# A change to a kernel

A Trainium2 kernel in Tile. Each change is traced through the code before it is run; then its result is given, and at the end why.

## The inputs

From the reference program:

~~~python
D_MODEL = 1024
BATCH = 1
SEQ = 1024
DEPTH = 1
CHUNK = 64
Q_BLOCK = 128
A_HEADS = 8
A_HEAD_DIM = 64
A_WIDTH = A_HEADS * A_HEAD_DIM
IDX_HEADS = 8
IDX_DIM = 64
TOPK_MAX = 256
REL_BUCKETS = 32
REL_MAX_DIST = 128
B_WIDTH = 512
CONV_K = 31
PLE_DIM = 256
EPS = 1e-6
IN_SIZES = (A_WIDTH, A_WIDTH, A_WIDTH, A_WIDTH,
            IDX_HEADS * IDX_DIM, IDX_DIM, IDX_HEADS,
            2 * B_WIDTH, B_WIDTH,
            D_MODEL, D_MODEL)
IN_WIDTH = 4 * A_WIDTH + IDX_HEADS * IDX_DIM + IDX_DIM + IDX_HEADS + 3 * B_WIDTH + 2 * D_MODEL
kernel_name = "hybrid_dsa_conformer_gated_block"
_first_inputs = setup_inputs
_narrow_inputs = setup_inputs
~~~

The reference program's inputs, by name, type and shape:

~~~text
x: float32 [1, 1024, 1024]
p: float32 [1, 1, 1024, 256]
norm_in_g: float32 [1, 1024]
w_in: float32 [1, 1024, 6216]
conv_w: float32 [1, 31, 1, 512]
conv_b: float32 [1, 512]
conv_ln_g: float32 [1, 512]
conv_ln_b: float32 [1, 512]
w_branch_a: float32 [1, 512, 1024]
w_branch_b: float32 [1, 512, 1024]
w_out: float32 [1, 1024, 1024]
ple_norm_g: float32 [1, 1024]
w_ple_gate: float32 [1, 1024, 1024]
w_ple_proj: float32 [1, 256, 1024]
rel_bias: float32 [32, 8]
final_norm_g: float32 [1024]
~~~

## The kernel

This version passes the check below.

~~~python
from contextlib import ExitStack
import concourse.bass as bass
import concourse.tile as tile
from concourse import mybir
from concourse._compat import with_exitstack
from concourse.masks import make_identity
F32 = mybir.dt.float32
F32R = mybir.dt.float32r
BF16 = mybir.dt.bfloat16
I32 = mybir.dt.int32
AF = mybir.ActivationFunctionType
OP = mybir.AluOpType
D = 1024
T = 1024
NK = 8
NH = 8
HD = 64
TOPK = 256
EPS = 1e-6
BIG = float(2.0 ** 100)
SENT = -3.0e38
TINY = float(2.0 ** -120)
ACT_CHAINS = ((2, 3, 4), (5, 6))
DVE_CHAINS = ((7,),)
C_Q, C_K, C_V, C_ZA, C_QI, C_KI = 0, 512, 1024, 1536, 2048, 2560
C_GA, C_GB, C_ZB, C_SA, C_SB = 2632, 3144, 3656, 4168, 5192
@with_exitstack
def hybrid_block(ctx: ExitStack, tc: tile.TileContext, x, p, norm_in_g, w_in, conv_w, conv_b,
                 conv_ln_g, conv_ln_b, w_branch_a, w_branch_b, w_out, ple_norm_g, w_ple_gate,
                 w_ple_proj, rel_bias, final_norm_g, onehot, out):
    nc = tc.nc
    def hp():
        return tc.high_priority(offset=8000)
    class Pool:
        def __init__(self, name, tags, side="left"):
            self.p = tc.alloc_tile_pool(name=name, bufs=1, side=side, reuse_waits="tile")
            self.name = name
            self.tags = {t: (words, bufs) for t, words, bufs in tags}
            self.n = 0
            for t, (words, bufs) in self.tags.items():
                self.p.tile([128, words], F32, tag=t, bufs=bufs, name=f"{name}_{t}_x")
            self.p.seal()
        def __call__(self, t, dt=F32, words=None):
            w, bufs = self.tags[t]
            n = w if words is None else words
            self.n += 1
            return self.p.tile([128, n * 2 if dt == BF16 else n], dt, tag=t, bufs=bufs,
                               name=f"{self.name}_{t}{self.n}")
        def close(self):
            self.p.release()
    pp = tc.alloc_tile_pool(name="ps", bufs=1, space=bass.MemoryType.PSUM)
    psum = pp.tile([128, 4096], F32, name="psum")
    dr = ctx.enter_context(tc.tile_pool(name="dr", bufs=1, space=bass.MemoryType.DRAM))
    def bank(b, n=512):
        return psum[:, b * 512:b * 512 + n]
    def f(ap):
        return ap.bitcast(F32)
    def k3(ap, k):
        return ap.rearrange("p (k t) -> p k t", k=k)
    d_q = dr.tile([NH, 2, HD, T], F32, name="d_q")
    d_kh = dr.tile([512, T], F32, name="d_kh")
    d_kl = dr.tile([512, T], F32, name="d_kl")
    d_za = dr.tile([512, T], F32, name="d_za")
    d_zb = dr.tile([512, T], F32, name="d_zb")
    d_sb = dr.tile([D, T], F32, name="d_sb")
    d_sa = dr.tile([D, T], F32, name="d_sa")
    d_yb = dr.tile([D, T], F32, name="d_yb")
    d_tp = dr.tile([NH, 128, 384], F32, name="d_tp")
    x2d = x.rearrange("b s d -> (b s) d")
    p2d = p.rearrange("l b s d -> (l b s) d")
    out2d = out.rearrange("b s d -> (b s) d")
    CP = Pool("c", [("c", 640, 1), ("k", 8, 1), ("t", 8, 1), ("d", 8, 1)])
    cslab = CP("c")
    cw = [0]
    def const(n):
        o = cw[0]
        cw[0] += n
        return cslab[:, o:o + n]
    ident = const(128)
    make_identity(nc, ident)
    ones = const(128)
    nc.vector.memset(ones, 1.0 / 512.0)
    gcol = const(16)
    ccol = const(4 * 34).rearrange("p (c k) -> p c k", c=4)
    nhalf = const(1)
    nc.vector.memset(nhalf, -0.5)
    rstat = const(8)
    rx = const(8)
    wtok = const(48)
    cnt = const(6)
    sgm = const(6)
    sg = const(6)
    kq = const(6)
    nk = const(6)
    ts = const(6)
    need = const(6)
    kq2 = const(6)
    mx = const(32)
    sm = const(16)
    rs = const(16)
    r2 = const(8)
    r3 = const(8)
    r2b = const(8)
    keep = CP("k").bitcast(I32)[:, 0:6]
    Tt = CP("t").bitcast(I32)[:, 0:6]
    cand = CP("d").bitcast(I32)[:, 0:6]
    WP = Pool("w", [("raw", 1024, 2), ("hi", 1024, 2), ("lo", 1024, 2)])
    SP = Pool("s", [("g", 512, 4)])
    HP = Pool("h", [("h0", 4096, 1), ("h1", 4096, 1), ("l0", 4096, 1), ("l1", 4096, 1)])
    hTh = [k3(HP(f"h{i}", F32R), NK) for i in range(2)]
    hTl = [k3(HP(f"l{i}", F32R), NK) for i in range(2)]
    MP = Pool("m", [("m", 2304, 1)], side="right")
    MK = MP("m", BF16)
    def stage(dt=F32):
        return SP("g", dt)
    XP = Pool("x", [("x", 1024, 8), ("j", 512, 1)], side="right")
    xt = [XP("x") for t in range(8)]
    jk = XP("j", BF16)
    st_g = stage()[:, 0:128]
    nc.sync.dma_start(st_g[0:8], norm_in_g.rearrange("l (k p) -> (l k) p", p=128))
    nc.sync.dma_start(st_g[8:16], ple_norm_g.rearrange("l (k p) -> (l k) p", p=128))
    for t in range(8):
        nc.sync.dma_start(xt[t], x2d[t * 128:(t + 1) * 128, :])
    aux = bank(3)
    nc.tensor.transpose(aux[:, 0:16], st_g[0:16], ident[0:16, 0:16])
    nc.vector.tensor_copy(gcol, aux[:, 0:16])
    bk = 0
    for t in range(8):
        nc.scalar.activation(jk, xt[t], AF.Square, accum_out=rstat[:, t:t + 1])
        nc.gpsimd.tensor_scalar(rx[:, t:t + 1], rstat[:, t:t + 1], 1.0 / D, EPS, OP.mult, OP.add)
        nc.gpsimd.tensor_tensor(rx[:, t:t + 1], rx[:, t:t + 1], nhalf, op=OP.pow)
    for t in range(8):
        nc.vector.tensor_scalar(xt[t], xt[t], rx[:, t:t + 1], None, OP.mult)
        if t % 4 == 3:
            for k in range(NK):
                b = bk % 8
                bk += 1
                for u in range(4):
                    nc.tensor.transpose(bank(b)[:, u * 128:(u + 1) * 128],
                                        xt[t - 3 + u][:, k * 128:(k + 1) * 128], ident)
                h_ = hTh[t // 4][:, k, :]
                l_ = hTl[t // 4][:, k, :]
                with tc.high_priority(offset=16000) if t < 4 else hp():
                    nc.scalar.activation(h_, bank(b), AF.Copy, scale=gcol[:, k:k + 1])
                    nc.vector.scalar_tensor_tensor(l_, bank(b), gcol[:, k:k + 1], f(h_), OP.mult, OP.subtract)
    XP.close()
    def wsrc(ap):
        return ap.rearrange("l (k p) c -> (l p) k c", p=128)
    wpools, wn = [WP], [0]
    def load_w(src, cols, nk_=NK, g=None, pool=None):
        if pool is None:
            wn[0] += 1
            pool = wpools[wn[0] % len(wpools)]
        w = sum(c[1] for c in cols)
        per = min(nk_, 1024 // w)
        his, los = [], []
        for a in range(0, nk_, per):
            raw = k3(pool("raw")[:, 0:per * w], per)
            hi = k3(pool("hi", F32R)[:, 0:per * w], per)
            lo = k3(pool("lo", F32R)[:, 0:per * w], per)
            o = 0
            for c0, n in cols:
                nc.sync.dma_start(raw[:, :, o:o + n], src[:, a:a + per, c0:c0 + n])
                o += n
            with hp():
                if g is None:
                    nc.scalar.copy(hi, raw)
                    nc.gpsimd.tensor_tensor(lo, raw, f(hi), op=OP.subtract)
                else:
                    for k in range(per):
                        gk = g[:, a + k:a + k + 1]
                        nc.scalar.activation(hi[:, k], raw[:, k], AF.Copy, scale=gk)
                        nc.vector.scalar_tensor_tensor(lo[:, k], raw[:, k], gk, f(hi[:, k]), OP.mult, OP.subtract)
            his += [hi[:, k] for k in range(per)]
            los += [lo[:, k] for k in range(per)]
        return his, los
    def cut(w, c0, m):
        return [(w[0][k][:, c0:c0 + m], w[1][k][:, c0:c0 + m]) for k in range(len(w[0]))]
    def hcut(t0, n):
        i, o = t0 // 512, t0 % 512
        return [(hTh[i][:, k, o:o + n], hTl[i][:, k, o:o + n]) for k in range(NK)]
    def mm3(o, Ls, Rs):
        n = len(Ls)
        for k in range(n):
            (lh, ll), (rh, rl) = Ls[k], Rs[k]
            nc.tensor.matmul(o, lh, rh, start=(k == 0), stop=False)
            nc.tensor.matmul(o, lh, rl, start=False, stop=False)
            nc.tensor.matmul(o, ll, rh, start=False, stop=(k == n - 1))
    mmb = [0]
    mbanks = [[0, 1, 2]]
    def mbank(n=512, m=128):
        b = mbanks[0][mmb[0] % len(mbanks[0])]
        mmb[0] += 1
        return psum[0:m, b * 512:b * 512 + n]
    def proj(w, c0, m, n0, n):
        o = mbank(n, m)
        mm3(o, cut(w, c0, m), hcut(n0, n))
        return o
    win = wsrc(w_in)
    WX = Pool("w3", [("raw", 1024, 2), ("hi", 1024, 2), ("lo", 1024, 2)])
    wpools.append(WX)
    UP = Pool("u", [("u", 1054, 9)])
    IP = Pool("i", [("S", 4224, 1), ("j", 512, 1), ("cs", 1024, 1), ("aj", 512, 1), ("gt", 512, 1), ("eq", 512, 1)],
              side="right")
    S = IP("S")
    wT = IP("cs")
    KH = UP("u", F32R, 1024)
    KL = UP("u", F32R, 1024)
    nblk = [128 * (i + 1) for i in range(8)]
    soff = {}
    o_ = 0
    for i in range(2, 8):
        soff[i] = o_
        o_ += nblk[i]
    w = load_w(win, [(C_KI, 72)])
    for hf in range(2):
        t0 = hf * 512
        o = proj(w, 0, 72, t0, 512)
        with hp():
            nc.scalar.copy(KH[0:64, t0:t0 + 512], o[0:64])
            nc.scalar.copy(KH[64:128, t0:t0 + 512], o[0:64])
            nc.vector.tensor_tensor(KL[0:64, t0:t0 + 512], o[0:64], f(KH[0:64, t0:t0 + 512]), op=OP.subtract)
            nc.vector.tensor_tensor(KL[64:128, t0:t0 + 512], o[0:64], f(KH[0:64, t0:t0 + 512]), op=OP.subtract)
            nc.scalar.copy(wT[0:8, t0:t0 + 512], o[64:72])
    for i in range(2, 8):
        nc.tensor.transpose(aux[:, (i - 2) * 8:(i - 1) * 8], wT[0:8, i * 128:(i + 1) * 128], ident[0:8, 0:8])
    nc.vector.tensor_scalar(wtok, aux[:, 0:48], float(HD ** -0.5 * NH ** -0.5), None, OP.mult)
    for m in range(4):
        w = load_w(win, [(C_QI + 128 * m, 128)])
        qs = [UP("u", F32R, 768) for e in range(2)]
        for t0, n in ((256, 256), (512, 512)):
            o = proj(w, 0, 128, t0, n)
            c = slice(t0 - 256, t0 - 256 + n)
            with hp():
                nc.scalar.copy(qs[0][0:64, c], o[0:64])
                nc.scalar.copy(qs[1][64:128, c], o[64:128])
                nc.vector.tensor_tensor(qs[0][64:128, c], o[0:64], f(qs[0][0:64, c]), op=OP.subtract)
                nc.vector.tensor_tensor(qs[1][0:64, c], o[64:128], f(qs[1][64:128, c]), op=OP.subtract)
        for e in range(2):
            h = 2 * m + e
            for i in range(2, 8):
                n = nblk[i]
                b_ = 4 + i % 2 + 2 * (h % 2) if i < 4 else 4 + 2 * ((i + h + 1) % 2)
                d = psum[:, b_ * 512:b_ * 512 + n]
                q_ = qs[e][:, (i - 2) * 128:(i - 1) * 128]
                for c in range(0, n, 512):
                    ce = min(c + 512, n)
                    nc.tensor.matmul(d[:, c:ce], q_, KH[:, c:ce], start=True, stop=False)
                    nc.tensor.matmul(d[:, c:ce], q_, KL[:, c:ce], start=False, stop=True)
                nc.scalar.activation(d, d, AF.Relu)
                s_ = S[:, soff[i]:soff[i] + n]
                wc = wtok[:, (i - 2) * 8 + h:(i - 2) * 8 + h + 1]
                if h == 0:
                    nc.vector.tensor_scalar(s_, d, wc, None, OP.mult)
                else:
                    nc.vector.scalar_tensor_tensor(s_, d, wc, s_, OP.mult, OP.add)
    moff = [64 * i * (i + 1) for i in range(8)]
    junk = IP("j", BF16)
    for i in range(2, 8):
        nc.vector.memset(nk[0:64, i - 2:i - 1], float(nblk[i] - 64 - (TOPK - 1)))
        nc.vector.memset(nk[64:128, i - 2:i - 1], float(nblk[i] - (TOPK - 1)))
    def sblk(i):
        return S[:, soff[i]:soff[i] + nblk[i]]
    def sentinel(i):
        e = soff[i] + nblk[i]
        nc.gpsimd.memset(S[0:64, e - 64:e], SENT)
    for i in range(2, 8):
        sentinel(i)
        nc.vector.tensor_scalar(junk[:, :nblk[i]], sblk(i), 0.0, 0.0, OP.is_ge, OP.add,
                                accum_out=cnt[:, i - 2:i - 1])
    nc.vector.tensor_scalar(sgm, cnt, TOPK - 0.5, None, OP.is_ge)
    nc.vector.tensor_scalar(sg, sgm, 2.0, -1.0, OP.mult, OP.add)
    nc.vector.tensor_scalar(kq, nk, -1.0, float(TOPK), OP.mult, OP.add)
    nc.vector.tensor_tensor(kq, kq, sgm, op=OP.mult)
    nc.vector.tensor_tensor(kq, kq, nk, op=OP.add)
    for i in range(2, 8):
        nc.vector.tensor_scalar(sblk(i), sblk(i), sg[:, i - 2:i - 1], None, OP.mult)
        sentinel(i)
    nc.vector.memset(Tt, 0)
    ajunk = IP("aj", BF16)
    for i in range(2, 7):
        nc.vector.tensor_scalar(kq2[:, i - 2:i - 1], kq[:, i - 2:i - 1], 2.0, -float(nblk[i]), OP.mult, OP.add)
    for bit in range(30, -1, -1):
        for ch in ACT_CHAINS:
            c = slice(ch[0] - 2, ch[-1] - 1)
            nc.vector.tensor_scalar(cand[:, c], Tt[:, c], ((1 << bit) - 1) - (1 << 31), None, OP.bitwise_or)
            for i in ch:
                nc.scalar.activation(ajunk[:, :nblk[i]], sblk(i), AF.Sign, bias=f(cand)[:, i - 2:i - 1],
                                     accum_out=cnt[:, i - 2:i - 1])
            nc.vector.tensor_tensor(keep[:, c], cnt[:, c], kq2[:, c], op=OP.is_ge)
            nc.vector.scalar_tensor_tensor(Tt[:, c], keep[:, c], bit, Tt[:, c], OP.logical_shift_left, OP.bitwise_or)
        for ch in DVE_CHAINS:
            c = slice(ch[0] - 2, ch[-1] - 1)
            nc.vector.tensor_scalar(cand[:, c], Tt[:, c], 1 << bit, None, OP.bitwise_or)
            for i in ch:
                nc.vector.tensor_scalar(junk[:, :nblk[i]], sblk(i), f(cand)[:, i - 2:i - 1], 0.0, OP.is_ge, OP.add,
                                        accum_out=cnt[:, i - 2:i - 1])
            nc.vector.tensor_tensor(keep[:, c], cnt[:, c], kq[:, c], op=OP.is_ge)
            nc.vector.scalar_tensor_tensor(Tt[:, c], keep[:, c], bit, Tt[:, c], OP.logical_shift_left, OP.bitwise_or)
    for ch in ACT_CHAINS:
        c = slice(ch[0] - 2, ch[-1] - 1)
        for i in ch:
            nc.vector.tensor_scalar(junk[:, :nblk[i]], sblk(i), f(Tt)[:, i - 2:i - 1], 0.0, OP.is_ge, OP.add,
                                    accum_out=cnt[:, i - 2:i - 1])
        nc.vector.tensor_tensor(sgm[:, c], cnt[:, c], kq[:, c], op=OP.is_ge)
        nc.vector.tensor_scalar(kq2[:, c], f(Tt)[:, c], 1.0 - 2.0 ** -24, None, OP.mult)
        nc.vector.tensor_tensor(ts[:, c], f(Tt)[:, c], kq2[:, c], op=OP.subtract)
        nc.vector.tensor_tensor(ts[:, c], ts[:, c], sgm[:, c], op=OP.mult)
        nc.vector.tensor_tensor(f(Tt)[:, c], kq2[:, c], ts[:, c], op=OP.add)
        nc.vector.tensor_scalar(sgm[:, c], f(Tt)[:, c], TINY, None, OP.is_gt)
        nc.vector.tensor_tensor(f(Tt)[:, c], f(Tt)[:, c], sgm[:, c], op=OP.mult)
    nc.vector.tensor_tensor(ts, f(Tt), sg, op=OP.mult)
    cs = IP("cs")
    gtm = IP("gt", BF16)
    eqm = IP("eq", BF16)
    for i in range(2, 8):
        n = nblk[i]
        c1 = slice(i - 2, i - 1)
        mk = MK[:, moff[i]:moff[i] + n]
        nc.vector.tensor_scalar(sblk(i), sblk(i), sg[:, c1], None, OP.mult)
        sentinel(i)
        nc.vector.tensor_scalar(gtm[:, :n], sblk(i), ts[:, c1], 0.0, OP.is_gt, OP.add, accum_out=cnt[:, c1])
        nc.vector.tensor_scalar(eqm[:, :n], sblk(i), ts[:, c1], BIG, OP.is_equal, OP.mult)
        nc.vector.tensor_scalar(need[:, c1], cnt[:, c1], -BIG, TOPK * BIG, OP.mult, OP.add)
        nc.vector.tensor_tensor_scan(cs[:, :n], eqm[:, :n], eqm[:, :n], 0.0, OP.add, OP.max)
        nc.vector.scalar_tensor_tensor(eqm[:, :n], cs[:, :n], need[:, c1], eqm[:, :n], OP.is_le, OP.mult)
        nc.vector.scalar_tensor_tensor(mk, gtm[:, :n], BIG, eqm[:, :n], OP.mult, OP.add)
        nc.vector.tensor_scalar(mk, mk, -BIG, None, OP.add)
    for i in range(2):
        nc.gpsimd.memset(MK[:, moff[i]:moff[i] + nblk[i]], 0.0)
        nc.gpsimd.memset(MK[0:64, moff[i] + nblk[i] - 64:moff[i] + nblk[i]], -BIG)
    mbanks[0] = [0, 1, 2, 4, 5]
    U, A = [None] * 4, [None] * 4
    cv = stage()
    nc.sync.dma_start(cv[0:31], conv_w.rearrange("l k o c -> (l k o) c"))
    nc.sync.dma_start(cv[31:32], conv_b)
    nc.sync.dma_start(cv[32:33], conv_ln_g)
    nc.sync.dma_start(cv[33:34], conv_ln_b)
    for c in range(4):
        nc.tensor.transpose(aux[:, 34 * c:34 * (c + 1)], cv[0:34, 128 * c:128 * (c + 1)], ident[0:34, 0:34])
    nc.vector.tensor_copy(ccol, aux[:, 0:136].rearrange("p (c k) -> p c k", c=4))
    for c in range(4):
        wg = load_w(win, [(C_GB + 128 * c, 128)])
        wa = load_w(win, [(C_GA + 128 * c, 128)])
        U[c] = UP("u")
        nc.gpsimd.memset(U[c][:, 0:30], 0.0)
        for hf in range(2):
            og = proj(wg, 0, 128, hf * 512, 512)
            s_ = stage()
            with hp():
                nc.scalar.activation(s_, og, AF.Sigmoid)
            oa = proj(wa, 0, 128, hf * 512, 512)
            with hp():
                nc.vector.tensor_tensor(U[c][:, 30 + hf * 512:30 + hf * 512 + 512], oa, s_, op=OP.mult)
        A[c] = UP("u", words=1024)
        nc.scalar.activation(A[c], U[c][:, 0:1024], AF.Identity, bias=ccol[:, c, 31:32], scale=ccol[:, c, 0:1])
        for j in range(1, 31):
            nc.vector.scalar_tensor_tensor(A[c], U[c][:, j:j + 1024], ccol[:, c, j:j + 1], A[c], OP.mult, OP.add)
    IP.close()
    for m in range(4):
        w = load_w(win, [(C_Q + 128 * m, 128)])
        for hf in range(2):
            t0 = hf * 512
            o = proj(w, 0, 128, t0, 512)
            a_, b_ = stage(F32R), stage(F32R)
            with hp():
                nc.scalar.activation(a_, o, AF.Copy, scale=0.125)
                nc.vector.scalar_tensor_tensor(b_, o, 0.125, f(a_), OP.mult, OP.subtract)
                for e in range(2):
                    nc.sync.dma_start(d_q[2 * m + e, 0, :, t0:t0 + 512], f(a_)[64 * e:64 * e + 64])
                    nc.sync.dma_start(d_q[2 * m + e, 1, :, t0:t0 + 512], f(b_)[64 * e:64 * e + 64])
    for m in range(4):
        w = load_w(win, [(C_K + 128 * m, 128)])
        for hf in range(2):
            t0 = hf * 512
            o = proj(w, 0, 128, t0, 512)
            a_, b_ = stage(F32R), stage(F32R)
            with hp():
                nc.scalar.copy(a_, o)
                nc.vector.tensor_tensor(b_, o, f(a_), op=OP.subtract)
                nc.sync.dma_start(d_kh[128 * m:128 * (m + 1), t0:t0 + 512], f(a_))
                nc.sync.dma_start(d_kl[128 * m:128 * (m + 1), t0:t0 + 512], f(b_))
    def gate(c0, dst, n, kind):
        for m in range(n):
            w = load_w(win, [(c0 + 128 * m, 128)])
            for hf in range(2):
                o = proj(w, 0, 128, hf * 512, 512)
                s_ = stage()
                with hp():
                    if kind == "raw":
                        nc.scalar.copy(s_, o)
                    else:
                        nc.scalar.activation(s_, o, AF.Sigmoid)
                    if kind == "silu":
                        nc.vector.tensor_tensor(s_, o, s_, op=OP.mult)
                    nc.sync.dma_start(dst[128 * m:128 * (m + 1), hf * 512:hf * 512 + 512], s_)
    gate(C_ZA, d_za, 4, "silu")
    gate(C_ZB, d_zb, 4, "silu")
    gate(C_SB, d_sb, 8, "sigmoid")
    YP = Pool("y", [("y", 1024, 8)], side="right")
    ZP = Pool("z", [("z", 512, 2)])
    z = [UP("u", words=1024) for s in range(2)]
    nc.gpsimd.tensor_tensor(z[0], A[0], A[1], op=OP.add)
    nc.gpsimd.tensor_tensor(z[0], z[0], A[2], op=OP.add)
    Yh = [YP("y", F32R) for c in range(4)]
    Yl = [YP("y", F32R) for c in range(4)]
    for hf in range(2):
        sl = slice(hf * 512, hf * 512 + 512)
        st = bank(6 + hf)
        z0, z1, z2 = z[0][:, sl], z[1][:, 0:512], z[1][:, 512:1024]
        nc.vector.tensor_tensor(z0, z0, A[3][:, sl], op=OP.add)
        nc.tensor.matmul(st, ones, z0, start=True, stop=True)
        for c in range(4):
            a_ = A[c][:, sl]
            nc.vector.tensor_tensor(a_, a_, st, op=OP.subtract)
            if c == 0:
                nc.scalar.activation(z0, a_, AF.Square)
            else:
                zc = z1 if c % 2 else z2
                nc.scalar.activation(zc, a_, AF.Square)
                nc.vector.tensor_tensor(z0, z0, zc, op=OP.add)
        nc.tensor.matmul(st, ones, z0, start=True, stop=True)
        nc.vector.tensor_scalar(z0, st, EPS, None, OP.add)
        nc.scalar.activation(z0, z0, AF.Sqrt)
        nc.vector.reciprocal(z0, z0)
        for c in range(4):
            a_ = A[c][:, sl]
            zc = z1 if c % 2 else z2
            s_ = ZP("z")
            nc.sync.dma_start(s_, d_zb[128 * c:128 * (c + 1), sl])
            nc.vector.tensor_tensor(a_, a_, z0, op=OP.mult)
            nc.scalar.activation(zc, a_, AF.Sigmoid, bias=ccol[:, c, 33:34], scale=ccol[:, c, 32:33])
            nc.scalar.activation(a_, a_, AF.Identity, bias=ccol[:, c, 33:34], scale=ccol[:, c, 32:33])
            nc.gpsimd.tensor_tensor(zc, zc, s_, op=OP.mult)
            nc.vector.tensor_tensor(a_, a_, zc, op=OP.mult)
            nc.scalar.copy(Yh[c][:, sl], a_)
            nc.vector.tensor_tensor(Yl[c][:, sl], a_, f(Yh[c][:, sl]), op=OP.subtract)
    gate(C_SA, d_sa, 8, "sigmoid")
    ZP.close()
    UP.close()
    rb, rbb, oh = stage(), stage(), stage()
    nc.sync.dma_start(rb[0:32, 0:8], rel_bias)
    nc.sync.dma_start(oh[0:32, 0:384], onehot)
    for h in range(NH):
        nc.vector.tensor_copy(rbb[0:32, 0:128], rb[0:32, h:h + 1].to_broadcast([32, 128]))
        nc.tensor.matmul(aux[:, 0:384], rbb[0:32, 0:128], oh[0:32, 0:384], start=True, stop=True)
        s_ = stage()[:, 0:384]
        nc.vector.tensor_copy(s_, aux[:, 0:384])
        nc.sync.dma_start(d_tp[h], s_)
    VP = Pool("v", [("v", 8192, 1)], side="right")
    VC = VP("v", F32R).rearrange("p (t h e) -> p t h e", t=8, h=8)
    for c in range(2):
        w = load_w(win, [(C_V + 256 * c, 256)])
        for t in range(8):
            o = mbank(256)
            mm3(o, hcut(t * 128, 128), cut(w, 0, 256))
            o4 = o.rearrange("p (h e) -> p h e", h=4)
            vh = VC[:, t, 4 * c:4 * c + 4, 0:64]
            vl = VC[:, t, 4 * c:4 * c + 4, 64:128]
            with hp():
                nc.scalar.copy(vh, o4)
                nc.vector.tensor_tensor(vl, o4, f(vh), op=OP.subtract)
    wpools.pop()
    WX.close()
    HP.close()
    EP = Pool("e", [("st", 1024, 5), ("P", 1024, 6), ("pth", 512, 2), ("ptl", 512, 2), ("d0", 512, 1), ("d1", 512, 1),
                    ("tp", 256, 2), ("mt", 256, 3), ("rb", 128, 1), ("ao", 1024, 1), ("za", 512, 1)], side="right")
    QP = Pool("q", [(f"{a}{m}", 1024, 1) for m in range(4) for a in "hl"])
    AH = [QP(f"h{m}", F32R) for m in range(4)]
    AL = [QP(f"l{m}", F32R) for m in range(4)]
    PD = [EP(f"d{j}", F32R) for j in range(2)]
    for j in range(2):
        nc.gpsimd.memset(f(PD[j])[:, 0:128], 0.0)
    pieces = {640: ((0, 256), (256, 640)), 768: ((0, 256), (256, 768)), 896: ((0, 384), (384, 896)),
              1024: ((0, 512), (512, 1024))}
    LB, PTB, OB, RB = [4, 5, 6], [0, 1], 2, 7
    cb = ct = cl = 0
    for h in range(NH):
        qs, kh, kl = EP("st", F32R), EP("st", F32R), EP("st", F32R)
        nc.sync.dma_start(f(qs), d_q[h].rearrange("s d t -> (s d) t"))
        for src, dst in ((d_kh, kh), (d_kl, kl)):
            for e in range(2):
                nc.sync.dma_start(f(dst)[64 * e:64 * e + 64], src[64 * h:64 * h + 64, :])
        tp = EP("tp")
        nc.sync.dma_start(tp, bass.AP(tensor=d_tp.tensor, offset=d_tp.offset + h * 128 * 384 + 127,
                                      ap=[[383, 128], [1, 256]]))
        if h % 2 == 0:
            ao = EP("ao")
        for j in range(4):
            pb = []
            for i in (2 * j, 2 * j + 1):
                n = nblk[i]
                P = EP("P")[:, :n]
                wl = min(n, 256)
                mt = EP("mt")[:, :wl]
                nc.gpsimd.tensor_tensor(mt, MK[:, moff[i] + n - wl:moff[i] + n], tp[:, 256 - wl:256], op=OP.add)
                q_ = qs[:, i * 128:(i + 1) * 128]
                init = 3.0e38
                cm = 4 * (cb % 8)
                c3 = slice(cb % 16, cb % 16 + 1)
                cb += 1
                for a, b in pieces.get(n, ((0, n),)):
                    L = bank(LB[cl % 3], b - a)
                    cl += 1
                    nc.tensor.matmul(L, q_, kh[:, a:b], start=True, stop=False)
                    nc.tensor.matmul(L, q_, kl[:, a:b], start=False, stop=True)
                    for u, v_ in ((a, min(b, n - wl)), (max(a, n - wl), b)):
                        if v_ <= u:
                            continue
                        mk = mt[:, u - (n - wl):v_ - (n - wl)] if u >= n - wl else MK[:, moff[i] + u:moff[i] + v_]
                        acc = mx[:, cm:cm + 1]
                        cm += 1
                        nc.vector.tensor_tensor_reduce(P[:, u:v_], L[:, u - a:v_ - a], mk, scale=-1.0, scalar=init,
                                                       op0=OP.add, op1=OP.min, accum_out=acc)
                        init = acc
                nc.scalar.activation(P, P, AF.Exp, bias=init, scale=-1.0, accum_out=sm[:, c3])
                pb.append(P)
            jc = slice(256 * (j % 2), 256 * (j % 2) + 256)
            O = bank(OB)[:, jc]
            R = bank(RB)[0:64, jc]
            c2 = slice(cb % 16 - 2 if cb % 16 else 14, cb % 16 or 16)
            rb = EP("rb").rearrange("p (b e) -> p b e", b=2)
            nc.vector.reciprocal(rs[:, c2], sm[:, c2])
            nc.vector.tensor_copy(rb, rs[:, c2].unsqueeze(2).to_broadcast([128, 2, 64]))
            for e in range(2):
                nc.tensor.transpose(R[:, 128 * e:128 * e + 128], rb[:, e, :], ident)
            for g in range(j + 1):
                pt = bank(PTB[ct % 2])
                ct += 1
                if g < j:
                    dst = (EP("pth", F32R), EP("ptl", F32R))
                    for u in range(2):
                        for e in range(2):
                            nc.tensor.transpose(pt[:, 256 * u + 128 * e:256 * u + 128 * e + 128],
                                                pb[e][:, (2 * g + u) * 128:(2 * g + u + 1) * 128], ident)
                    sl = slice(0, 512)
                    kts = ((2 * g, 0), (2 * g + 1, 256))
                else:
                    dst = PD
                    nc.tensor.transpose(pt[:, 128:256], pb[1][:, (2 * g + 1) * 128:(2 * g + 2) * 128], ident)
                    nc.tensor.transpose(pt[:, 256:384], pb[0][:, 2 * g * 128:(2 * g + 1) * 128], ident)
                    nc.tensor.transpose(pt[:, 384:512], pb[1][:, 2 * g * 128:(2 * g + 1) * 128], ident)
                    sl = slice(128, 512)
                    kts = ((2 * g, 256), (2 * g + 1, 0))
                nc.scalar.copy(dst[0][:, sl], pt[:, sl])
                nc.vector.tensor_tensor(dst[1][:, sl], pt[:, sl], f(dst[0][:, sl]), op=OP.subtract)
                for kt, c in kts:
                    for s in range(2):
                        nc.tensor.matmul(O, VC[:, kt, h, :], dst[s][:, c:c + 256],
                                         start=(g == 0 and kt == 2 * g and s == 0),
                                         stop=(g == j and kt == 2 * g + 1 and s == 1))
            ar = ao[64 * (h % 2):64 * (h % 2) + 64, 256 * j:256 * j + 256]
            nc.scalar.copy(ar, O[64:128])
            nc.vector.tensor_tensor(ar, O[0:64], ar, op=OP.add)
            nc.vector.tensor_tensor(ar, R, ar, op=OP.mult)
            if j % 2 == 1:
                cols = slice(512 * (j // 2), 512 * (j // 2) + 512)
                if h % 2 == 1:
                    r_ = slice(64 * (h - 1), 64 * (h + 1))
                    za = EP("za")
                    nc.sync.dma_start(za, d_za[r_, cols])
                    a_, b_ = AH[h // 2][:, cols], AL[h // 2][:, cols]
                    nc.gpsimd.tensor_tensor(ao[:, cols], ao[:, cols], za, op=OP.mult)
                    nc.scalar.copy(a_, ao[:, cols])
                    nc.gpsimd.tensor_tensor(b_, ao[:, cols], f(a_), op=OP.subtract)
    mbanks[0] = [3]
    wbb = wsrc(w_branch_b)
    for m in range(8):
        wb = load_w(wbb, [(128 * m, 128)], 4)
        for hf in range(2):
            sl = slice(hf * 512, hf * 512 + 512)
            s_ = stage()
            nc.sync.dma_start(s_, d_sb[128 * m:128 * (m + 1), sl])
            o = mbank()
            mm3(o, cut(wb, 0, 128), [(Yh[k][:, sl], Yl[k][:, sl]) for k in range(4)])
            with hp():
                nc.vector.tensor_tensor(s_, o, s_, op=OP.mult)
                nc.sync.dma_start(d_yb[128 * m:128 * (m + 1), sl], s_)
    EP.close()
    VP.close()
    YP.close()
    MP.close()
    FP = Pool("f", [("sa", 1024, 4), ("yb", 1024, 4)])
    GP = Pool("g", [(a, 4096, 1) for a in ("h0", "h1", "l0", "l1")], side="right")
    Mh = [k3(GP(f"h{i}", F32R), NK) for i in range(2)]
    Ml = [k3(GP(f"l{i}", F32R), NK) for i in range(2)]
    W2 = Pool("w2", [("raw", 1024, 2), ("hi", 1024, 4), ("lo", 1024, 4)], side="right")
    wba = wsrc(w_branch_a)
    fb = 0
    for m in range(8):
        if m % 2 == 0:
            wa = load_w(wba, [(128 * m, 256)], 4)
        sa, yb = FP("sa"), FP("yb")
        nc.sync.dma_start(sa, d_sa[128 * m:128 * (m + 1), :])
        nc.sync.dma_start(yb, d_yb[128 * m:128 * (m + 1), :])
        for hf in range(2):
            sl = slice(hf * 512, hf * 512 + 512)
            o = bank(fb % 8)
            fb += 1
            mm3(o, cut(wa, 128 * (m % 2), 128), [(AH[k][:, sl], AL[k][:, sl]) for k in range(4)])
            with hp():
                nc.vector.tensor_tensor(sa[:, sl], o, sa[:, sl], op=OP.mult)
                nc.vector.tensor_tensor(sa[:, sl], sa[:, sl], yb[:, sl], op=OP.add)
                nc.scalar.copy(Mh[hf][:, m, :], sa[:, sl])
                nc.vector.tensor_tensor(Ml[hf][:, m, :], sa[:, sl], f(Mh[hf][:, m, :]), op=OP.subtract)
    FP.close()
    QP.close()
    def mcut(t):
        tt = slice((t % 4) * 128, (t % 4) * 128 + 128)
        return [(Mh[t // 4][:, k, tt], Ml[t // 4][:, k, tt]) for k in range(NK)]
    OPL = Pool("o", [("x2", 8192, 1), ("j", 512, 1), ("ph", 2048, 1), ("pl", 2048, 1), ("fg", 1024, 1)])
    X2 = OPL("x2").rearrange("p (t c) -> p t c", t=8)
    for t in range(8):
        nc.sync.dma_start(X2[:, t], x2d[t * 128:(t + 1) * 128, :])
    jk2 = OPL("j", BF16)
    wo = wsrc(w_out)
    eb = 0
    for c in range(4):
        w = load_w(wo, [(256 * c, 256)], pool=W2)
        for t in range(8):
            o = bank(eb % 6, 256)
            eb += 1
            mm3(o, mcut(t), cut(w, 0, 256))
            xs = X2[:, t, 256 * c:256 * c + 256]
            with hp():
                nc.vector.tensor_tensor(xs, o, xs, op=OP.add)
            if c == 3:
                nc.scalar.activation(jk2, X2[:, t], AF.Square, accum_out=rstat[:, t:t + 1])
                nc.gpsimd.tensor_scalar(r2[:, t:t + 1], rstat[:, t:t + 1], 1.0 / D, EPS, OP.mult, OP.add)
                nc.gpsimd.tensor_tensor(r2[:, t:t + 1], r2[:, t:t + 1], nhalf, op=OP.pow)
                tt = slice((t % 4) * 128, (t % 4) * 128 + 128)
                for a in range(2):
                    pt = bank(6 + a)
                    for k in range(4):
                        nc.tensor.transpose(pt[:, k * 128:(k + 1) * 128],
                                            X2[:, t, (4 * a + k) * 128:(4 * a + k + 1) * 128], ident)
                    pt4 = k3(pt, 4)
                    kk = slice(4 * a, 4 * a + 4)
                    h_, l_ = Mh[t // 4][:, kk, tt], Ml[t // 4][:, kk, tt]
                    nc.scalar.copy(h_, pt4)
                    nc.vector.tensor_tensor(l_, pt4, f(h_), op=OP.subtract)
    PH = k3(OPL("ph", F32R), 2)
    PL = k3(OPL("pl", F32R), 2)
    for a in range(2):
        pr = [k3(stage(), 2) for u in range(2)]
        for u in range(2):
            r0 = 512 * a + 256 * u
            nc.sync.dma_start(pr[u], p2d[r0:r0 + 256].rearrange("(t p) c -> p t c", p=128))
        for k in range(2):
            pt = bank(6 + k)
            for u in range(4):
                nc.tensor.transpose(pt[:, u * 128:(u + 1) * 128], pr[u // 2][:, u % 2, k * 128:(k + 1) * 128], ident)
            sl = slice(a * 512, a * 512 + 512)
            nc.scalar.copy(PH[:, k, sl], pt)
            nc.vector.tensor_tensor(PL[:, k, sl], pt, f(PH[:, k, sl]), op=OP.subtract)
    FG = OPL("fg")
    nc.sync.dma_start(FG, bass.AP(tensor=final_norm_g.tensor, offset=final_norm_g.offset, ap=[[0, 128], [1, D]]))
    wgt = wsrc(w_ple_gate)
    wpj = wsrc(w_ple_proj)
    def final(t):
        for a in (0, 512):
            o_ = X2[:, t, a:a + 512]
            nc.vector.scalar_tensor_tensor(o_, o_, r3[:, t:t + 1], FG[:, a:a + 512], OP.mult, OP.mult)
            nc.sync.dma_start(out2d[t * 128:(t + 1) * 128, a:a + 512], o_)
    for c in range(4):
        w = load_w(wgt, [(256 * c, 256)], NK, gcol[:, 8:16], W2)
        we = load_w(wpj, [(256 * c, 256)], 2)
        for t in range(8):
            tt = slice(t * 128, (t + 1) * 128)
            oe = bank(eb % 8, 256)
            o = bank((eb + 1) % 8, 256)
            eb += 2
            mm3(oe, [(PH[:, k, tt], PL[:, k, tt]) for k in range(2)],
                cut(we, 0, 256))
            mm3(o, mcut(t), cut(w, 0, 256))
            s_ = stage()[:, 0:256]
            xs = X2[:, t, 256 * c:256 * c + 256]
            with hp():
                nc.scalar.activation(s_, o, AF.Sigmoid, scale=r2[:, t:t + 1])
                nc.vector.tensor_tensor(s_, oe, s_, op=OP.mult)
                nc.vector.tensor_tensor(xs, xs, s_, op=OP.add)
            t1 = slice(t, t + 1)
            if c == 2:
                nc.scalar.activation(jk2[:, 0:768], X2[:, t, 0:768], AF.Square, accum_out=rstat[:, t1])
                nc.gpsimd.tensor_scalar(r2b[:, t1], rstat[:, t1], 1.0 / D, EPS, OP.mult, OP.add)
            if c == 3:
                nc.scalar.activation(jk2[:, 0:256], xs, AF.Square, accum_out=rx[:, t1])
                nc.gpsimd.tensor_scalar(r3[:, t1], rx[:, t1], 1.0 / D, r2b[:, t1], OP.mult, OP.add)
                nc.gpsimd.tensor_tensor(r3[:, t1], r3[:, t1], nhalf, op=OP.pow)
                if t >= 2:
                    final(t - 2)
    for t in (6, 7):
        final(t)
    OPL.close()
    W2.close()
    GP.close()
    SP.close()
    WP.close()
    CP.close()
    pp.release()
_INS = ['x', 'p', 'norm_in_g', 'w_in', 'conv_w', 'conv_b', 'conv_ln_g', 'conv_ln_b', 'w_branch_a', 'w_branch_b',
        'w_out', 'ple_norm_g', 'w_ple_gate', 'w_ple_proj', 'rel_bias', 'final_norm_g']
_OUTS = [((1, 1024, 1024), 'float32')]
def _bucket(n):
    if n < 8:
        return n
    for b, e in ((8, 12), (9, 16), (10, 23), (11, 32), (12, 46), (13, 64), (14, 91)):
        if n < e:
            return b
    return 15
def _onehot():
    import numpy as _np
    o = _np.zeros((32, 384), _np.float32)
    for j in range(384):
        rel = j - 255
        o[_bucket(abs(rel)) + (16 if rel > 0 else 0), j] += 1.0
        o[15, j] -= 1.0
    return o
def kernel(**inputs):
    import numpy as _np
    import concourse.bacc as _bacc
    import concourse.tile as _tile
    from concourse import mybir as _mybir
    from concourse.bass_utils import run_bass_kernel_spmd as _run
    nc = _bacc.Bacc("TRN2", target_bir_lowering=False, num_devices=1)
    arrays, args = {}, []
    host = {n: _np.ascontiguousarray(inputs[n]) for n in _INS}
    host['onehot'] = _onehot()
    for name, a in host.items():
        arrays[f"in_{name}_dram"] = a
        args.append(nc.dram_tensor(f"in_{name}_dram", a.shape, _mybir.dt.from_np(a.dtype), kind="ExternalInput").ap())
    for i, (shape, dtype) in enumerate(_OUTS):
        dt = _mybir.dt.from_np(_np.dtype(dtype))
        args.append(nc.dram_tensor(f"out_{i}_dram", shape, dt, kind="ExternalOutput").ap())
    with _tile.TileContext(nc) as tc:
        hybrid_block(tc, *args)
    r = _run(nc, [arrays], core_ids=[0])
    return r.results[0]["out_0_dram"]
~~~

## The check

Each version is built for the chip and then run in the instruction-level simulator with its race detector on. The run must end, and the outputs must be finite and agree with the reference within bounds. A version can fail by a data race, a semaphore race, a deadlock, NaN or inf, wrong values, a read of memory that it has not written, or a refusal by the build. The simulator fills memory that was never written with NaN and refuses most reads of bytes that still belong to an earlier tile. Tile gives a tile its slot at its first write; tiles of one tag take their slots in the order in which the code first writes them, while other ready work may be reordered; a deadlock over slots is found when the kernel is built. The race detector takes semaphore waits and drains, with what follows from them, as order. Queue order serves between TensorE's matmuls and transposes, except in the row-tile case below; on another engine it does not order a compute instruction's write after an earlier compute instruction's read, whatever the distance. It also counts as data races, when nothing orders them, two engines on one PSUM bank and 32-partition quadrant, reads included; two matmuls from different row tiles of one tiling mode into one bank and quadrant; and two Pool instructions in which different Q7 cores both read or both write the same 16 partitions, the cores being counted from each operand's start partition. A wait on an engine's compute instruction covers its earlier compute instructions. Most reads of SBUF or PSUM bytes last written under another tensor's name are refused, padding included.

## Change 1, to the kernel above

~~~diff
--- before.py
+++ after.py
@@ -111,8 +111,10 @@
     hTl = [k3(HP(f"l{i}", F32R), NK) for i in range(2)]
     MP = Pool("m", [("m", 2304, 1)], side="right")
     MK = MP("m", BF16)
+    spools, sn = [SP], [0]
     def stage(dt=F32):
-        return SP("g", dt)
+        sn[0] += 1
+        return spools[1 if len(spools) > 1 and sn[0] % 3 == 0 else 0]("g", dt)
     XP = Pool("x", [("x", 1024, 8), ("j", 512, 1)], side="right")
     xt = [XP("x") for t in range(8)]
     jk = XP("j", BF16)
@@ -199,6 +201,8 @@
     win = wsrc(w_in)
     WX = Pool("w3", [("raw", 1024, 2), ("hi", 1024, 2), ("lo", 1024, 2)])
     wpools.append(WX)
+    SX = Pool("sx", [("g", 512, 2)])
+    spools.append(SX)
     UP = Pool("u", [("u", 1054, 9)])
     IP = Pool("i", [("S", 4224, 1), ("j", 512, 1), ("cs", 1024, 1), ("aj", 512, 1), ("gt", 512, 1), ("eq", 512, 1)],
               side="right")
@@ -380,30 +384,25 @@
                 nc.vector.tensor_tensor(b_, o, f(a_), op=OP.subtract)
                 nc.sync.dma_start(d_kh[128 * m:128 * (m + 1), t0:t0 + 512], f(a_))
                 nc.sync.dma_start(d_kl[128 * m:128 * (m + 1), t0:t0 + 512], f(b_))
-    def gate(c0, dst, n, kind):
+    def gate(c0, dst, n, func):
         for m in range(n):
             w = load_w(win, [(c0 + 128 * m, 128)])
             for hf in range(2):
                 o = proj(w, 0, 128, hf * 512, 512)
                 s_ = stage()
                 with hp():
-                    if kind == "raw":
-                        nc.scalar.copy(s_, o)
-                    else:
-                        nc.scalar.activation(s_, o, AF.Sigmoid)
-                    if kind == "silu":
-                        nc.vector.tensor_tensor(s_, o, s_, op=OP.mult)
+                    nc.scalar.activation(s_, o, func)
                     nc.sync.dma_start(dst[128 * m:128 * (m + 1), hf * 512:hf * 512 + 512], s_)
-    gate(C_ZA, d_za, 4, "silu")
-    gate(C_ZB, d_zb, 4, "silu")
-    gate(C_SB, d_sb, 8, "sigmoid")
+    gate(C_ZA, d_za, 4, AF.Silu)
+    gate(C_ZB, d_zb, 4, AF.Silu)
+    gate(C_SB, d_sb, 8, AF.Sigmoid)
     YP = Pool("y", [("y", 1024, 8)], side="right")
-    ZP = Pool("z", [("z", 512, 2)])
     z = [UP("u", words=1024) for s in range(2)]
     nc.gpsimd.tensor_tensor(z[0], A[0], A[1], op=OP.add)
     nc.gpsimd.tensor_tensor(z[0], z[0], A[2], op=OP.add)
     Yh = [YP("y", F32R) for c in range(4)]
     Yl = [YP("y", F32R) for c in range(4)]
+    zb = [None] * 4
     for hf in range(2):
         sl = slice(hf * 512, hf * 512 + 512)
         st = bank(6 + hf)
@@ -426,8 +425,10 @@
         for c in range(4):
             a_ = A[c][:, sl]
             zc = z1 if c % 2 else z2
-            s_ = ZP("z")
-            nc.sync.dma_start(s_, d_zb[128 * c:128 * (c + 1), sl])
+            if hf == 0:
+                zb[c] = UP("u", words=1024)
+                nc.sync.dma_start(zb[c], d_zb[128 * c:128 * (c + 1), :])
+            s_ = zb[c][:, sl]
             nc.vector.tensor_tensor(a_, a_, z0, op=OP.mult)
             nc.scalar.activation(zc, a_, AF.Sigmoid, bias=ccol[:, c, 33:34], scale=ccol[:, c, 32:33])
             nc.scalar.activation(a_, a_, AF.Identity, bias=ccol[:, c, 33:34], scale=ccol[:, c, 32:33])
@@ -435,8 +436,7 @@
             nc.vector.tensor_tensor(a_, a_, zc, op=OP.mult)
             nc.scalar.copy(Yh[c][:, sl], a_)
             nc.vector.tensor_tensor(Yl[c][:, sl], a_, f(Yh[c][:, sl]), op=OP.subtract)
-    gate(C_SA, d_sa, 8, "sigmoid")
-    ZP.close()
+    gate(C_SA, d_sa, 8, AF.Sigmoid)
     UP.close()
     rb, rbb, oh = stage(), stage(), stage()
     nc.sync.dma_start(rb[0:32, 0:8], rel_bias)
@@ -460,6 +460,8 @@
             with hp():
                 nc.scalar.copy(vh, o4)
                 nc.vector.tensor_tensor(vl, o4, f(vh), op=OP.subtract)
+    spools.pop()
+    SX.close()
     wpools.pop()
     WX.close()
     HP.close()
~~~

### Trace

1. The diff, in order.
   - `stage` now counts calls in `sn`. Every third call takes a tile from `spools[1]` once that list has two entries.
   - `SX`, tag "g", 512 words, 2 slots, opens on the left between `WX` and `UP`.
   - `gate` takes a function, so one ACTIVATE replaces Sigmoid plus a Vector multiply. `d_za` and `d_zb` now use `AF.Silu`.
   - `ZP` (512 words, 2 slots) is gone. `zb = [None] * 4` is added.
   - In the layer norm loop, `s_` becomes a half of `zb[c]`, a 1024-word tile of tag "u" in `UP`, loaded by one DMA at `hf == 0`.
   - The last gate takes `AF.Sigmoid`, and `ZP.close()` is gone. After the V loop come `spools.pop()` and `SX.close()`.

2. `stage` routing. `st_g` is call 1, before `SX` exists, so `len(spools)` is 1 and index 0 is used. `cv` is call 2 and goes to `SP`. The first sigmoid stage of the convolution is call 3 and goes to `SX`, then calls 4 and 5 go to `SP`, and call 6 to `SX`. A pair such as `a_, b_` can be split over both pools, which is harmless because each tile is written and read through its own handle. The longest holding is `rb, rbb, oh`: three held tiles plus a rotating `s_`. Whatever the phase, at most two of the three are in `SP` and one in `SX`, since exactly one of three successive calls is divisible by 3. Each pool keeps at least one slot for `s_`, whose last reader is the DMA into `d_tp[h]`. After the pop, index 0 is used again. This routing closes.

3. Stack order and space. The left side opens CP, WP, SP, HP, WX, SX, UP and closes UP, SX, WX, HP, so it stays last-in first-out.
   Bytes on the left with UP open: CP 2656, WP 24576, SP 8192, HP 65536, WX 24576, SX 4096, UP 9 x 4224 = 38016 with padding. The sum is 167648. With MP 9216 and YP 32768 on the right, the total is 209632. The earlier version had ZP's 4096 at this point in place of SX's 4096, so the total is the same. During IP the total is 167648 + 9216 + 29184 = 206048. The usable size is about 208 KiB, or 212992, as the Trainium skill's "SBUF — State Buffer" page gives it. With VP open, UP is closed: 129632 + 74752 = 204384. All fit.

4. `gate`. The ACTIVATE reads a PSUM bank and writes fp32 SBUF, both legal for the Scalar engine. The removed Vector multiply was a second reader of the bank, and now only the ACTIVATE reads it. silu(x) = x * sigmoid(x), so the intended value is unchanged. The Trainium skill's "ScalarE: Activation LUTs" page lists `Silu` among the functions. The DMA follows the ACTIVATE by a read-after-write on `s_`.

5. The `zb` DMA source. `d_zb[128 * c:128 * (c + 1), :]` is `[128, 1024]`, and the destination is `[128, 1024]` fp32. Both halves of `d_zb` are written by `gate(C_ZB, ...)` earlier in the code, and the dependency is on the DRAM tile. `s_ = zb[c][:, sl]` reads columns the DMA wrote, 0 to 511 for hf 0 and 512 to 1023 for hf 1. Shape and content are right.

6. Slots of tag "u": 9. The question is how many tiles are live at once.
   Earlier tiles: KH, KL and eight `qs` end with the index matmuls. Each `U[c]` ends with tap 30 of its convolution, so all four U slots can be free by now.
   Live at the loop: A[0..3] is 4, z[0] and z[1] are 2, in all 6. That leaves 3 slots.
   At hf 0, c 0: `zb[0]` takes the seventh. At c 1, `zb[1]` takes the eighth. At c 2, `zb[2]` takes the ninth. At c 3, `zb[3]` would be the tenth.
   The unwritten placeholder made in `Pool.__init__` takes no slot, since a slot is given at first write.

7. Can one of the nine be released before `zb[3]` is first written?
   - A[0..3]: each is used again at hf 1 by `nc.vector.tensor_tensor(a_, a_, st, op=OP.subtract)`, then read by `nc.scalar.copy(Yh[c][:, sl], a_)`.
   - z[0]: hf 1 writes its second half. z[1]: hf 1 reuses both halves.
   - zb[0..2]: each is read at hf 1 by `nc.gpsimd.tensor_tensor(zc, zc, s_, op=OP.mult)`.
   So every release needs the finishing part of hf 1.

8. Could other ready work run hf 1 ahead of hf 0, c 3, to free a slot? At hf 0, c 3, `zc` is `z1`. The Pool multiply into `z1` reads `zb[3]`, and then `nc.vector.tensor_tensor(a_, a_, zc, op=OP.mult)` reads `z1`.
   At hf 1, c 1, `nc.scalar.activation(zc, a_, AF.Square)` writes the same bytes, `z[1][:, 0:512]`, and must come after both. `z0` of hf 1 sums that square before the variance matmul, Sqrt and reciprocal. The multiplication by `z0` comes before the last access of every A half at hf 1.
   For `zb[0]`, hf 1's Pool multiply at c 0 takes `zc = z2`, written by a Sigmoid of `a_` after the product with `z0`. That also needs the Square at c 1.
   The chain is: `zb[3]`'s DMA needs a slot; each slot needs hf 1's finish; that needs hf 1's Square into `z1`; that needs hf 0's Pool multiply; that needs `zb[3]`'s DMA. The cycle is closed, and it rests on data dependencies, so no reordering breaks it.

9. The count was checked against the constants of the passing code. There `ZP` supplied the loads, so only 6 "u" tiles were live in this loop and 9 sufficed. Within the convolution the peak is at c 3: A[0..2], U[3], A[3], plus a trailing U. The new loop is the only place that asks for ten.

10. Remaining places. `gate(C_SA, ...)` and `UP.close()` come later. `SX` tiles used by the gates are released after their DMAs.

11. Weighing: routing, space, operands and the Silu gates raise nothing. The tenth live "u" tile, `zb[3]`, waits for a slot that only work behind it can free. A deadlock over slots is found at the build, ahead of any simulated instruction. The forecast is a deadlock.

Verdict before the run: it deadlocks (chance of passing: 4 in 100).

### Result

The version deadlocked.

~~~text
DeadlockException: Deadlock detected!
Tile u_u24_3641 (needed by I-3642, InstDMACopy from kernel.py::430) is waiting for a slot of tag 'u' of pool 'u' (bufs=9); all of that tag's slots are held by u_u12_1600, u_u14_1748, u_u16_1896, u_u18_2044, u_u19_3585, u_u20_3586, u_u21_3614, u_u22_3623, u_u23_3632.
Tile w_hi74_6543 (needed by I-6546, InstTensorCopy from kernel.py::169) is waiting for a slot of tag 'hi' of pool 'w' (bufs=2); all of that tag's slots are held by w_hi68_4227, w_hi71_4233.
Tile w_raw79_6618 (needed by I-6621, InstDMACopy from kernel.py::165) is waiting for a slot of tag 'raw' of pool 'w' (bufs=2); all of that tag's slots are held by w_raw73_6542, w_raw76_6580.
Tile s_g73_6624 (needed by I-6625, InstDMACopy from kernel.py::575) is waiting for a slot of tag 'g' of pool 's' (bufs=4); all of that tag's slots are held by s_g69_6548, s_g70_6564, s_g71_6586, s_g72_6602.
If the tiles on a line above must be live at the same time, raise bufs= for their tag or give some of them another tag.
  line 737, in kernel: with _tile.TileContext(nc) as tc:
~~~

## Trying a fix

Steps 6 to 8 found it: u_u24_3641 is zb[3], and the nine slots it waits for hold A[0..3] (u12, u14, u16, u18), z (u19, u20) and zb[0..2] (u21 to u23). The repair can supply whole-row storage outside "u"; bufs=10 would reach 213856 bytes.

~~~diff
--- before.py
+++ after.py
@@ -427,5 +427,5 @@
             zc = z1 if c % 2 else z2
             if hf == 0:
-                zb[c] = UP("u", words=1024)
+                zb[c] = f(Yl[c])
                 nc.sync.dma_start(zb[c], d_zb[128 * c:128 * (c + 1), :])
             s_ = zb[c][:, sl]
~~~

Each row of d_zb now lands in Yl[c], whose eight-slot tag already holds it. Every half is read by the Pool multiply before the Vector subtract overwrites that same half, so Tile orders the pair. Live "u" tiles fall to six and no space is added. The waits on w and s tiles should clear with UP. The remaining risk is what the build stop hid, chiefly AF.Silu in the simulator and its values, and the closing of SX. Chance of passing: 82 in 100.

The patched version passed the check.

The pass confirms that the deadlock is gone and that `AF.Silu`, the split `stage` and the closing of `SX` satisfy the check; the patched version was not run on a chip. The patch cures the fault for the check and keeps all four whole-row loads. It gives up only the separate "u" tiles. The Vector subtract into `Yl[c]` comes after the Pool read of `zb[c]`, since its input is computed from the product that reads `zb[c]`. The load gains a wait: it is now the first write of `Yl[c]`, so it waits for the last use of the `IP` tiles on those bytes. No other place needs mending.

## Why change 1 failed

The deciding rule is the check's: Tile gives a slot at the first write, and a slot is free again only after the last use of its tile. Before the change `ZP` rotated half-row tiles, each last read in its own trip of `c`, so none was carried from hf 0 to hf 1 and "u" held six tiles in this loop.

On a chip. The build stops while the instructions are being ordered, so no program exists and nothing reaches a chip.

The trace in hindsight. Steps 6 to 8 decided it and hold: the count of ten, the releases that need hf 1, and the chain through `z1`. Step 3's byte sums recount correctly, and they also rule out a tenth slot of tag "u" beside `YP`, against the 212992 bytes it names.

The patched version keeps the split `stage`, the `SX` pool and the `AF.Silu` gates, so the check accepts the points closed in steps 2 to 4. The build of the failing version stopped before any of them could be simulated.

To carry over. When tiles are moved from a rotating pool into another pool's tag and held across an outer loop's trips, count every tile of that tag still used in a later trip against its slots. Then check whether a release depends on the load that is waiting.
